# A change to a kernel

A Trainium2 kernel in raw Bass. Each change is traced through the code before it is run; then its result is given, and at the end why.

## The inputs

From the reference program:

~~~python
D_MODEL = 1024
BATCH = 1
SEQ = 512
DEPTH = 2
CHUNK = 128
A_GROUPS = 4
A_GROUP_DIM = 128
A_WIDTH = A_GROUPS * A_GROUP_DIM
DIL_WINDOWS = (128, 512, 2048)
DIL_RATES = (1, 4, 16)
N_DIL = 3
B_HEADS = 8
B_HEAD_DIM = 64
B_WIDTH = B_HEADS * B_HEAD_DIM
ROPE_DIM = B_HEAD_DIM // 4
ROPE_THETA = 500000.0
C_WIDTH = 512
C_KERNEL = 31
D_WIDTH = 512
D_KERNEL = 3
D_FF = -(-8 * D_MODEL // (3 * 256)) * 256
EPS = 1e-6
NEG_INF = -1e30
AB_IN = 2 * A_WIDTH + 3 * N_DIL * B_HEADS * B_HEAD_DIM
AB_OUT = A_WIDTH + B_WIDTH
CD_IN = 2 * C_WIDTH + 3 * D_WIDTH
CD_OUT = C_WIDTH + D_WIDTH
N_AB = (DEPTH + 1) // 2
N_CD = DEPTH // 2
kernel_name = 'hybrid_gmlp_dilattn_conformer_shortconv'
_drawn_inputs = setup_inputs
def setup_inputs(seed: int = 0) -> dict:
    key = jax.random.key(seed)
    ks = jax.random.split(key, 24)
    f32 = jnp.float32
    def nrm(k, shape, scale):
        return jax.random.normal(k, shape, f32) * scale
    def gain(k, shape):
        return 1.0 + 0.05 * jax.random.normal(k, shape, f32)
    return {
        'x': jax.random.normal(ks[0], (BATCH, SEQ, D_MODEL), f32),
        'ab_norm_g': gain(ks[1], (N_AB, D_MODEL)),
        'ab_w_in': nrm(ks[2], (N_AB, D_MODEL, AB_IN), D_MODEL ** -0.5),
        'sgu_norm_g': gain(ks[3], (N_AB, A_WIDTH)),
        'sgu_norm_b': nrm(ks[4], (N_AB, A_WIDTH), 0.02),
        'sgu_w': nrm(ks[5], (N_AB, A_GROUPS, CHUNK, CHUNK), 0.5 * CHUNK ** -0.5),
        'sgu_bias': gain(ks[6], (N_AB, A_GROUPS, CHUNK)),
        'q_norm_g': gain(ks[7], (N_AB, N_DIL, B_HEAD_DIM)),
        'k_norm_g': gain(ks[8], (N_AB, N_DIL, B_HEAD_DIM)),
        'ab_w_out': nrm(ks[9], (N_AB, AB_OUT, D_MODEL), AB_OUT ** -0.5),
        'cd_norm_g': gain(ks[10], (N_CD, D_MODEL)),
        'cd_w_in': nrm(ks[11], (N_CD, D_MODEL, CD_IN), D_MODEL ** -0.5),
        'conv_c_w': nrm(ks[12], (N_CD, C_KERNEL, C_WIDTH), C_KERNEL ** -0.5),
        'conv_c_b': nrm(ks[13], (N_CD, C_WIDTH), 0.02),
        'c_ln_g': gain(ks[14], (N_CD, C_WIDTH)),
        'c_ln_b': nrm(ks[15], (N_CD, C_WIDTH), 0.02),
        'conv_d_w': nrm(ks[16], (N_CD, D_KERNEL, D_WIDTH), D_KERNEL ** -0.5),
        'cd_w_out': nrm(ks[17], (N_CD, CD_OUT, D_MODEL), CD_OUT ** -0.5),
        'ffn_norm_g': gain(ks[18], (DEPTH, D_MODEL)),
        'ffn_w_gate': nrm(ks[19], (DEPTH, D_MODEL, D_FF), D_MODEL ** -0.5),
        'ffn_w_up': nrm(ks[20], (DEPTH, D_MODEL, D_FF), D_MODEL ** -0.5),
        'ffn_w_down': nrm(ks[21], (DEPTH, D_FF, D_MODEL), D_FF ** -0.5),
    }
def setup_inputs(seed=0):
    import zlib
    import numpy as np
    out = dict(_drawn_inputs(seed))
    spreads = {}
    factors = {'sgu_norm_g': 5.646,
     'sgu_norm_b': 26.966,
     'q_norm_g': 8.0,
     'k_norm_g': 8.0,
     'conv_c_b': 4.637,
     'c_ln_g': 3.362,
     'c_ln_b': 8.0,
     'sgu_bias': 3.072}
    for name, (base, spread) in spreads.items():
        noise = np.random.default_rng([zlib.crc32(name.encode()), seed]).standard_normal(out[name].shape)
        drawn = base * np.exp(spread * noise) if base else spread * noise
        out[name] = __import__('jax').numpy.asarray(drawn.astype(out[name].dtype))
    for name, factor in factors.items():
        out[name] = (out[name] * factor).astype(out[name].dtype)
    return out
~~~

## The kernel

This version passes the check below. Parts that the changes do not touch are left out, as marked.

~~~python
from contextlib import ExitStack
import concourse.bass as bass
from concourse import mybir
F32 = mybir.dt.float32
F32R = mybir.dt.float32r
I32 = mybir.dt.int32
ALU = mybir.AluOpType
ACT = mybir.ActivationFunctionType
P = 128
T = 512
D = 1024
KD = D // P
FF = 2816
NF = FF // P
TB = T // P
HALF = NF // 2
PAIRS = 4
NB_SLOTS = 9
A_SLOTS = 8
AB_SLOTS = A_SLOTS + NB_SLOTS * PAIRS + NB_SLOTS
GU_SLOTS = 2 * NF
DN_SLOTS = 2 * KD
CD_SLOTS = 20
CDO_SLOTS = 8
C_TAPS = 31
D_TAPS = 3
KEYS = T + 2 * P
EPS = 1e-6
# ... lines 29 to 31 left out
S_FFN0 = AB_SLOTS
S_DN0 = S_FFN0 + GU_SLOTS
S_CD = S_DN0 + DN_SLOTS
S_FFN1 = S_CD + CD_SLOTS + CDO_SLOTS
S_DN1 = S_FFN1 + GU_SLOTS
V_QK = 0
V_AB, V_F0, V_CD, V_F1 = 6, 14, 22, 30
V_CW = 38
V_CB = V_CW + 4 * C_TAPS
V_LG = V_CB + 4
V_LB = V_LG + 4
V_DW = V_LB + 4
V_N = V_DW + 4 * D_TAPS
C_ID = 0
# ... lines 46 to 50 left out
MISC = 2
SC = 3
PT = 5
OB = 7
STAT, BC = 7, 6
def build(nc, x_cls, x_nat, w_ab, w_dn0, w_cd, w_dn1, vecs_d, consts_d, rows_d, sguw_d, masks_d, rope_d, out):
    with ExitStack() as ctx:
        def alloc(c, name, shape, dt=F32):
            return c.enter_context(nc.sbuf_tensor(name, shape, dt))
        def sem(name):
            return ctx.enter_context(nc.semaphore(name))
        xres = alloc(ctx, "xres", [P, KD, T])
        xg_hi = alloc(ctx, "xg_hi", [P, KD, T], F32R)
        xg_lo = alloc(ctx, "xg_lo", [P, KD, T], F32R)
# ... lines 65 to 67 left out
        sq_acc = alloc(ctx, "sq_acc", [P, T])
        sq_buf = alloc(ctx, "sq_buf", [P, 2, T])
        tmp = alloc(ctx, "tmp", [P, 2, T])
        vecs = alloc(ctx, "vecs", [P, V_N])
# ... lines 72 to 82 left out
        ident = consts[:, C_ID:C_ID + P]
        with ExitStack() as ab:
# ... lines 85 to 91 left out
            with ExitStack() as a:
                vg = alloc(a, "vg", [P, 4, T])
# ... lines 94 to 104 left out
        with ExitStack() as ffn:
            h_hi = alloc(ffn, "h_hi", [P, NF, T], F32R)
            h_lo = alloc(ffn, "h_lo", [P, NF, T], F32R)
            g_act = alloc(ffn, "g_act", [P, 2, T])
        with ExitStack() as cd:
            ccat_hi = alloc(cd, "ccat_hi", [P, KD, T], F32R)
            ccat_lo = alloc(cd, "ccat_lo", [P, KD, T], F32R)
            c_in = alloc(cd, "c_in", [P, 4, T])
            c_acc = alloc(cd, "c_acc", [P, 4, T])
            c_gate = alloc(cd, "c_gate", [P, 2, T])
            c_sig = alloc(cd, "c_sig", [P, 2, T])
# ... lines 116 to 126 stand in the diff
        dve = sem("dve")
        xh_ready, xg_ready, sq_ready, sq_used = sem("xh_ready"), sem("xg_ready"), sem("sq_ready"), sem("sq_used")
        stat_ready, rstd_tok, bc_ready, rstd_ready = (
            sem(n) for n in ("stat_ready", "rstd_tok", "bc_ready", "rstd_ready"))
        a_lin, gelu_done, sguw_masked, vt_ready, ln_ready, mix_ready, cat_f, cat_h, cat_l = (
            sem(n) for n in ("a_lin", "gelu_done", "sguw_masked", "vt_ready", "ln_ready", "mix_ready",
                             "cat_f", "cat_h", "cat_l"))
        qkv_used, qk_cur_ready = sem("qkv_used"), sem("qk_cur_ready")
        scores_ready, scores_used, exp_done, probs_ready, pt_ready, pt_out, pv_done = (
            sem(n) for n in ("scores_ready", "scores_used", "exp_done", "probs_ready", "pt_ready", "pt_out",
                             "pv_done"))
        misc_ready, misc_used, rq_ready = sem("misc_ready"), sem("misc_used"), sem("rq_ready")
        out_ready, out_used = sem("out_ready"), sem("out_used")
        up_used, lin_ready, silu_done, h_f, h_h, h_ready, dn_used = (
# ... lines 141 to 146 stand in the diff
            return raw[:, (s % 3) * KD * P:(s % 3 + 1) * KD * P]
        def raw_late(q, tiles):
            return raw[:, (q % 4) * HALF * P:((q % 4) * HALF + tiles) * P]
        def hi_lo_ab(s):
            o = (s % 3) * 16 * P
            return split[:, o:o + KD * P], split[:, o + KD * P:o + 2 * KD * P]
        def hi_lo_late(q, tiles):
            o = (q % 2) * 22 * P
            return split[:, o:o + tiles * P], split[:, o + tiles * P:o + 2 * tiles * P]
# ... lines 156 to 161 left out
        def _(sp):
            def load(dst, src, s_):
                sp.dma_start(dst, src).then_inc(s_, 16)
# ... lines 165 to 177 stand in the diff
            with sp.Fori(1, 6) as i:
                for b in range(3):
                    sp.wait_ge(lo_ready, 3 * i + (b - 2))
                    slot(w_ab, 3 * i + b, raw_ab(b), raw3[b])
            sp.wait_ge(xg_ready, KD)
            sp.wait_ge(sq_used, KD)
# ... lines 184 to 211 left out
        def _(pool):
# ... lines 213 to 215 left out
            def lo_part(s, src, hi_lo):
                hi, lo = hi_lo
                pool.wait_ge(hi_ready, s + 1)
                pool.tensor_tensor(lo, src, hi.bitcast(F32), ALU.subtract).then_inc(lo_ready, 1)
            with pool.Fori(0, 17) as i:
                for b in range(3):
# ... lines 222 to 254 stand in the diff
                if s >= 3:
                    act.wait_ge(slot_done, s - 2)
                act.activation(hi_lo_ab(s)[0], raw_ab(s), ACT.Copy).then_inc(hi_ready, 1)
                act.wait_ge(a_lin, j + 1)
                dst = vg[:, j, :] if j < 4 else u[:, j - 4, :]
                act.activation(natural(dst), classes(tmp[:, j % 2, :]), ACT.Gelu).then_inc(gelu_done, 1)
# ... lines 261 to 274 left out
            def pair_stage(st, attn, proj=True):
                for j in range(NB_SLOTS):
# ... lines 277 to 280 left out
                    if attn and j < 8:
                        attention_softmax(j, n)
                    if not (isinstance(st, int) and s + 2 >= AB_SLOTS):
                        act.wait_ge(raw3[(j + 1) % 3], 16 * (3 * st + (S_PAIR + j + 2) // 3 + 1))
# ... lines 285 to 291 stand in the diff
                        bank = MISC if j == 8 else j % 2
                        if j < 6:
                            if attn:
                                act.wait_ge(qk_cur_ready, 6 * st)
                            act.activation(qk_next[:, j, :], ps[:, bank, :], ACT.Copy)
                            if j >= 2:
                                act.wait_ge(misc_ready, misc_ssq(st, j // 2 - 1, attn))
# ... lines 299 to 303 left out
                        else:
                            if j == 6 and attn:
                                act.wait_ge(misc_ready, misc_base(st, attn) + 3)
                            act.activation(v_raw[:, j - 6, :], ps[:, bank, :], ACT.Copy).then_inc(qkv_used, 1)
                if attn:
                    concat_hi(st + 3, 4 + st, tmp[:, 0, :])
            pair_stage(0, False)
# ... lines 311 to 330 stand in the diff
                    for h in range(2):
                        f = 2 * i + (f0 + h)
                        act.wait_ge(lin_ready, f + 1)
                        act.activation(g_act[:, 0, :], tmp[:, 0, :], ACT.Silu).then_inc(silu_done, 1)
                        for e in range(2):
                            b = 2 * h + e + 3
                            tiles = next_tiles if last and b >= 4 else KD
                            hi_late(4 * i + (s0 + b), b % 4, tiles, 64 * 0 + 16 * (i + (q0 // 4 + b // 4 + 1)))
                            if e == 0:
                                act.wait_ge(h_f, f + 1)
                                dst = h_hi[:, f - f0, :] if isinstance(i, int) else \
                                    h_hi[:, bass.ds(2 * i + h, 1), :].rearrange("p a t -> p (a t)")
                                act.activation(dst, g_act[:, 1, :], ACT.Copy).then_inc(h_h, 1)
                n = GU_SLOTS // 4
# ... lines 345 to 368 stand in the diff
                    n_cat += 1
                if q == 21:
                    for i in range(4):
                        act.wait_ge(xc_ready, i + 1)
                        act.wait_ge(sq_used, 3 * KD + i - 1)
                        act.activation(sq_buf[:, i % 2, :], c_acc[:, i, :], ACT.Square).then_inc(sq_ready, 1)
                if q == 22:
                    for i in range(4):
                        act.wait_ge(cn_ready, i + 1)
                        act.activation(c_in[:, i, :], c_acc[:, i, :], ACT.Silu, scale=vecs[:, V_LG + i:V_LG + i + 1],
                                       bias=vecs[:, V_LB + i:V_LB + i + 1]).then_inc(csilu_done, 1)
# ... lines 380 to 394 stand in the diff
        def _(pe):
            def passes(out_, hi, lo, t, m_hi, m_lo, first, last):
                w_hi, w_lo = hi[:, t * P:(t + 1) * P], lo[:, t * P:(t + 1) * P]
                pe.matmul(out_, w_hi, m_hi, start=first, stop=False)
                pe.matmul(out_, w_hi, m_lo, start=False, stop=False)
                return pe.matmul(out_, w_lo, m_hi, start=False, stop=last)
            def project(s, hi_lo, bank, act_hi, act_lo, kts=range(KD), ready=None):
                pe.wait_ge(lo_ready, s + 1)
                for t, k in enumerate(kts):
                    if ready is not None:
                        pe.wait_ge(ready[0], ready[1] + k + 1)
                    last = passes(ps[:, bank, :], *hi_lo, t, act_hi[:, k, :], act_lo[:, k, :], t == 0,
                                  t == len(kts) - 1)
                last.then_inc(slot_done, 1)
            def norm_sums(which, mean_col):
                pe.wait_ge(sq_used, (8, 16, 24, 28, 36)[which - 1])
                for r in range(TB):
                    last = pe.matmul(ps[:, STAT, r:r + 1], sq_acc[:, r * P:(r + 1) * P],
                                     consts[:, mean_col:mean_col + 1], start=True, stop=True)
                last.then_inc(stat_ready, 1)
            def norm_spread(which):
                pe.wait_ge(rstd_tok, which)
                for r in range(TB):
                    last = pe.transpose(ps[:, BC, r * P:(r + 1) * P],
                                        rstd_t[:, r:r + 1].to_broadcast([P, P]), ident)
                last.then_inc(bc_ready, 1)
# ... lines 421 to 432 stand in the diff
                rows_ = slice(64 * h, 64 * h + 64)
                cls = slice(r * P, (r + 1) * P)
                if j:
# ... lines 436 to 440 left out
            def turn(n):
                pe.wait_ge(probs_ready, n + 1)
                for c in range(KEYS // P):
                    last = pe.transpose(probsT[:, c * P:(c + 1) * P], prob[:, c * P:(c + 1) * P], ident)
                last.then_inc(pt_ready, 1)
            def weigh(j, n):
# ... lines 447 to 449 left out
                for c, (g, blk) in enumerate(blocks):
                    last = pe.matmul(ps[64 * h:64 * h + 64, OB, r * P:(r + 1) * P],
# ... lines 452 to 472 left out
            def head_spread(b, t, k, st):
                misc_done_before(k)
                pe.wait_ge(rq_ready, 3 * st + b + 1)
                for r in range(TB):
                    c = (t * TB + r) * 2
                    last = pe.transpose(ps[:, MISC, r * P:(r + 1) * P],
                                        wide[:, c * 64:(c + 2) * 64], ident)
                last.then_inc(misc_ready, 1)
            def pair_stage(st, attn, proj=True):
                base = misc_base(st, attn)
                nv = 3 if attn else 0
                for j in range(NB_SLOTS):
# ... lines 485 to 495 left out
                    if attn and j == 1:
                        turn_v(2, st, base + 2)
                    if proj:
                        if j in (2, 4, 6):
                            head_sums(j // 2 - 1, base + nv + 3 * (j // 2 - 1), st)
# ... lines 501 to 513 stand in the diff
                            pe.wait_ge(qkv_used, 9 * st + j - 1)
# ... lines 515 to 521 stand in the diff
                            pe.wait_ge(qkv_used, 9 * st)
                        else:
# ... lines 524 to 535 stand in the diff
                            for c in range(TB):
                                last = pe.matmul(ps[:, SC + g, c * P:(c + 1) * P], vg[:, c, g * P:(g + 1) * P],
                                                 sguw[:, g, :], start=True, stop=True)
                            last.then_inc(mix_ready, 1)
                    if attn and j >= 1:
# ... lines 541 to 552 left out
            for n in range(KD):
                pe.wait_ge(out_used, max(KD, 6 + n))
                last = passes(ps[:, n % 3, :], hi, lo, n, cat_hi[:, KD - 1, :], cat_lo[:, KD - 1, :], True, True)
                last.then_inc(out_ready if n < KD - 1 else slot_done, 1)
            def gate_up(s0, q0, f0, which):
                def body(i, first):
                    for b in range(4):
                        if not first:
                            pe.wait_ge(up_used if b % 2 else lin_ready, 2 * i + (f0 + b // 2 - 1))
                        elif b == 0:
# ... lines 563 to 569 stand in the diff
                    body(i, False)
            xg_base = {2: KD, 3: 2 * KD, 4: 3 * KD}
            norm_index = {2: 2, 3: 3, 4: 5}
            def down(s1, f0, n0):
                def body(i, first):
                    for b in range(4):
                        bank = 4 + b // 2
# ... lines 577 to 588 stand in the diff
                body(0, True)
                with pe.Fori(1, DN_SLOTS // 4) as i:
                    body(i, False)
            gate_up(S_FFN0, 0, 0, 2)
            down(S_DN0, 0, 0)
            e = 0
            pe.wait_ge(dn_used, KD)
            for q in range(CD_SLOTS):
                if e >= 6:
# ... lines 598 to 604 stand in the diff
                q = CD_SLOTS + m
                hi, lo = hi_lo_late(q, KD)
                pe.wait_ge(lo_ready, S_CD + q + 1)
                for n in range(2):
                    pe.wait_ge(cd_used, e - 5)
                    for t in range(4):
                        last = passes(ps[:, e % 6, :], hi, lo, 4 * n + t, ccat_hi[:, 4 * half + t, :],
                                      ccat_lo[:, 4 * half + t, :], t == 0, t == 3)
                    if n == 0:
                        last.then_inc(cdo_ready, 1)
# ... lines 615 to 621 stand in the diff
                last.then_inc(mean_ready, 1)
            pe.wait_ge(ccat_l, 4)
            out_slot(0, 1)
# ... lines 625 to 636 left out
        def _(v):
            order = [0, 0]
            def link(ins, fence=True):
                order[1] += 1
                ins.then_inc(dve, 1)
                if fence:
                    v.wait_ge(dve, order[0] + order[1])
            def gate():
                link(v.memset(gate_cell[:], 0.0), fence=False)
            def rsqrt(n):
                m, y, t, h = (z[:, 0:n] for z in (st_m, st_y, st_t, st_h))
                link(v.tensor_scalar(t.bitcast(I32), m.bitcast(I32), 1, None, ALU.logical_shift_right), fence=False)
                link(v.tensor_scalar(h, m, -0.5, None, ALU.mult))
                link(v.tensor_scalar(y.bitcast(I32), t.bitcast(I32), -1.0, MAGIC, ALU.mult, ALU.add))
                for _ in range(3):
# ... lines 652 to 663 stand in the diff
                rsqrt(TB)
                v.tensor_copy(rstd_t[:], st_y[:, 0:TB]).then_inc(rstd_tok, 1)
                if spread:
                    v.wait_ge(bc_ready, which)
# ... lines 668 to 694 stand in the diff
                gate()
                v.tensor_tensor_reduce(out=sm[:], in0=scores, in1=masks[:, j % TB, :], scale=-0.125, scalar=BIG,
                                       op0=ALU.add, op1=ALU.min, accum_out=nmax[:, j % 2:j % 2 + 1])\
# ... lines 698 to 706 left out
            def head_factors(b, k):
# ... lines 708 to 710 left out
                for t in range(2):
                    ins = v.tensor_tensor(m4[:, t, :, :],
# ... lines 713 to 715 left out
                ins = v.tensor_scalar(st_m[:, 0:16], st_m[:, 0:16], EPS, None, ALU.add)
# ... lines 717 to 753 left out
            def pair_stage(st, attn, proj=True):
                base = misc_base(st, attn)
                nv = 3 if attn else 0
                for j in range(NB_SLOTS):
# ... lines 758 to 773 left out
                    if proj and j in (3, 5, 7):
                        rotate((j - 3) // 2)
                    if attn and j == 0:
                        v_out(1, base + 1)
# ... lines 778 to 784 stand in the diff
                        if j == 0:
                            v.wait_ge(xnat_loaded, 16)
                        v.tensor_tensor(xres[:, j, :], xres[:, j, :], ps[:, j % 2, :], ALU.add).then_inc(out_used, 1)
                if proj:
# ... lines 789 to 810 left out
            def gmlp_gate():
                for g in range(4):
# ... lines 813 to 816 left out
                    bias = rows[:, 2, g * P:(g + 1) * P].unsqueeze(1).to_broadcast([P, TB, P])
# ... lines 818 to 831 left out
            with v.Fori(1, PAIRS) as st:
                order[0], order[1] = (st - 1) * per + start, 0
                pair_stage(st, True)
                assert order[1] == per, order[1]
            order[0], order[1] = 0, start + 3 * per
            pair_stage(PAIRS, True, proj=False)
# ... lines 838 to 844 stand in the diff
                        f = 2 * i + (f0 + h)
                        v.wait_ge(slot_done, 4 * i + (s0 + 2 * h + 1))
                        scaled(tmp[:, 0, :], 2 * h).then_inc(lin_ready, 1)
                        v.wait_ge(slot_done, 4 * i + (s0 + 2 * h + 2))
                        scaled(tmp[:, 1, :], 2 * h + 1).then_inc(up_used, 1)
                        v.wait_ge(up_used, f + 1)
                        v.wait_ge(silu_done, f + 1)
                        v.tensor_tensor(g_act[:, 1, :], g_act[:, 0, :], tmp[:, 1, :], ALU.mult).then_inc(h_f, 1)
# ... lines 853 to 892 stand in the diff
                scaled(tmp[:, i % 2, :], (2 * i) % 6).then_inc(cd_used, 1)
                v.wait_ge(slot_done, S_CD + 2 * i + 2)
                if i >= 2:
# ... lines 896 to 902 stand in the diff
                v.wait_ge(slot_done, S_CD + b + 1)
                scaled(tmp[:, 0, :], b % 6).then_inc(cd_used, 1)
                conv_steps(CONV_STEP, 4)
                v.wait_ge(slot_done, S_CD + b + 2)
                scaled(tmp[:, 1, :], (b + 1) % 6).then_inc(cd_used, 1)
                v.wait_ge(cd_used, b + 2)
# ... lines 909 to 925 left out
            def add_out(m):
                nonlocal e
                for n in range(2):
                    if n == 0:
                        v.wait_ge(cdo_ready, m + 1)
                    else:
                        v.wait_ge(slot_done, S_CD + CD_SLOTS + m + 1)
# ... lines 933 to 945 stand in the diff
            v.wait_ge(bc_ready, 4)
            for i in range(4):
                v.tensor_tensor(c_acc[:, i, :], c_acc[:, i, :], ps[:, BC, :], ALU.mult).then_inc(cn_ready, 1)
            for i in range(4):
# ... lines 950 to 960 stand in the diff
CONV_EARLY = 10
CONV_STEP = 6
def misc_base(st, attn):
    return 9 + 12 * (st - 1) if attn else 0
# ... lines 965 to 969 left out
def kernel(**inputs):
# ... lines 971 to 977 left out
    def slot(w, c, ks=k8):
        return _tiles(w, [c] * len(ks), ks)
# ... lines 980 to 996 left out
    def down(layer):
        w = a["ffn_w_down"][layer]
        return np.stack([slot(w, 128 * n, list(range(HALF * h, HALF * h + HALF))) for n in range(8) for h in range(2)])
    w_ab = np.stack(slots + gate_up(0))
# ... lines 1001 to 1012 left out
    x_cls = np.ascontiguousarray(x.reshape(128, KD, 128, 4).transpose(0, 1, 3, 2).reshape(128, KD, T))
# ... lines 1014 to 1021 left out
    vecs = np.concatenate(qk + [cols(a["ab_norm_g"][0]), cols(a["ffn_norm_g"][0]), cols(a["cd_norm_g"][0]),
                                cols(a["ffn_norm_g"][1]), taps(a["conv_c_w"][0]), cols(a["conv_c_b"][0]),
                                cols(a["c_ln_g"][0]), cols(a["c_ln_b"][0]), taps(a["conv_d_w"][0])], axis=1)
# ... lines 1025 to 1056 left out
    for name in arrays:
        arrays[name] = np.ascontiguousarray(arrays[name])
        args.append(nc.dram_tensor(name, arrays[name].shape, _mybir.dt.float32, kind="ExternalInput").ap())
# ... lines 1060 to 1064 left out
~~~

## The check

Each version is built for the chip and then run in the instruction-level simulator with its race detector on. The run must end, and the outputs must be finite and agree with the reference within bounds. A version can fail by a data race, a semaphore race, a deadlock, NaN or inf, wrong values, a read of memory that it has not written, or a refusal by the build. The simulator fills memory that was never written with NaN and refuses most reads of bytes that still belong to an earlier tile. The race detector takes semaphore waits and drains, with what follows from them, as order. Queue order serves between TensorE's matmuls and transposes, except in the row-tile case below; on another engine it does not order a compute instruction's write after an earlier compute instruction's read, whatever the distance. It also counts as data races, when nothing orders them, two engines on one PSUM bank and 32-partition quadrant, reads included; two matmuls from different row tiles of one tiling mode into one bank and quadrant; and two Pool instructions in which different Q7 cores both read or both write the same 16 partitions, the cores being counted from each operand's start partition. A wait on an engine's compute instruction covers its earlier compute instructions. Most reads of SBUF or PSUM bytes last written under another tensor's name are refused, padding included.

## Change 1, to the kernel above

~~~diff
--- before.py
+++ after.py
@@ -116,11 +116,13 @@
             d_y = alloc(cd, "d_y", [P, 2, T])
             d_z = alloc(cd, "d_z", [P, 2, T])
             d_out = alloc(cd, "d_out", [P, 2, T])
+            prods = alloc(cd, "prods", [P, 3, T])
         ps = ctx.enter_context(nc.psum_tensor("ps", [P, 8, T], F32))
         scores = ps[:, SC:SC + 2, :].rearrange("p b t -> p (b t)")[:, 0:KEYS]
         probsT = ps[:, PT:PT + 2, :].rearrange("p b t -> p (b t)")[:, 0:KEYS]
-        x_loaded, xnat_loaded, const_loaded, a_loaded, rope_loaded, masks_loaded = (
-            sem(n) for n in ("x_loaded", "xnat_loaded", "const_loaded", "a_loaded", "rope_loaded", "masks_loaded"))
+        x_loaded = [sem(f"x_loaded_{k}") for k in range(KD)]
+        vecs_loaded, xnat_loaded, const_loaded, a_loaded, rope_loaded, masks_loaded = (
+            sem(n) for n in ("vecs_loaded", "xnat_loaded", "const_loaded", "a_loaded", "rope_loaded", "masks_loaded"))
         raw3 = [sem(f"raw3_{i}") for i in range(3)]
         raw4 = [sem(f"raw4_{i}") for i in range(4)]
         hi_ready, lo_ready, slot_done = sem("hi_ready"), sem("lo_ready"), sem("slot_done")
@@ -141,6 +143,7 @@
             sem(n) for n in ("up_used", "lin_ready", "silu_done", "h_f", "h_h", "h_ready", "dn_used"))
         cd_used, cgate_act, ccat_f, ccat_h, ccat_l, conv, mean_ready, xc_ready = (
             sem(n) for n in ("cd_used", "cgate_act", "ccat_f", "ccat_h", "ccat_l", "conv", "mean_ready", "xc_ready"))
+        c_ready, prod_ready, prod_added = sem("c_ready"), sem("prod_ready"), sem("prod_added")
         cn_ready, csilu_done, cdo_ready, stored = (
             sem(n) for n in ("cn_ready", "csilu_done", "cdo_ready", "stored"))
         def raw_ab(s):
@@ -165,13 +168,14 @@
             def slot(dram, index, dst, s_):
                 load(dst, dram[index, :, :] if isinstance(index, int) else
                      dram[bass.ds(index, 1), :, :].rearrange("a p n -> p (a n)"), s_)
-            load(vecs[:], vecs_d, const_loaded)
             slot(w_ab, 0, raw_ab(0), raw3[0])
+            load(vecs[:], vecs_d, vecs_loaded)
             for k in range(KD):
-                load(xres[:, k, :], x_cls[:, k, :], x_loaded)
+                load(xres[:, k, :], x_cls[:, k, :], x_loaded[k])
+                if k in (3, 7):
+                    s = k // 4 + 1
+                    slot(w_ab, s, raw_ab(s), raw3[s])
             load(consts[:], consts_d, const_loaded)
-            for s in (1, 2):
-                slot(w_ab, s, raw_ab(s), raw3[s])
             load(sguw[:], sguw_d, a_loaded)
             load(rows[:], rows_d, a_loaded)
             load(rope[:], rope_d, rope_loaded)
@@ -222,33 +226,55 @@
                     lo_part(3 * i + b, raw_ab(b), hi_lo_ab(b))
             for s in (51, 52):
                 lo_part(s, raw_ab(s), hi_lo_ab(s))
-            for start, n, tiles in ((S_FFN0, GU_SLOTS, KD), (S_DN0, DN_SLOTS, HALF),
-                                    (S_CD, CD_SLOTS + CDO_SLOTS + GU_SLOTS, KD), (S_DN1, DN_SLOTS, HALF)):
+            def lo_phase(start, n, tiles):
                 with pool.Fori(0, n // 4) as i:
                     for b in range(4):
                         lo_part(4 * i + (start + b), raw_late(b, tiles), hi_lo_late(b, tiles))
+            lo_phase(S_FFN0, GU_SLOTS, KD)
+            lo_phase(S_DN0, DN_SLOTS, HALF)
+            d = 1
+            for q in range(20):
+                lo_part(S_CD + q, raw_late(q, KD), hi_lo_late(q, KD))
+                for _ in range(2 if q >= 3 else 0):
+                    if d < C_TAPS:
+                        pool.wait_ge(prod_ready, d + 1)
+                        if d > 1:
+                            pool.wait_ge(prod_added, d - 1)
+                        pool.tensor_tensor(c_acc[:, 0, d:T], c_acc[:, 0, d:T], prods[:, d % 3, 0:T - d], ALU.add)\
+                            .then_inc(prod_added, 1)
+                        d += 1
+            assert d == C_TAPS
+            lo_phase(S_CD + 20, CDO_SLOTS + GU_SLOTS, KD)
+            lo_phase(S_DN1, DN_SLOTS, HALF)
         @block.scalar
         def _(act):
             def hi_late(s, q, tiles, fills):
                 act.wait_ge(raw4[q % 4], fills)
                 act.wait_ge(slot_done, s - 1)
                 act.activation(hi_lo_late(q, tiles)[0], raw_late(q, tiles), ACT.Copy).then_inc(hi_ready, 1)
-            def norm_tiles(which, col):
-                for k in range(KD):
-                    if which == 0:
-                        act.wait_ge(x_loaded, 16 * KD)
-                    act.activation(xg_hi[:, k, :], xres[:, k, :], ACT.Identity,
-                                   scale=vecs[:, col + k:col + k + 1]).then_inc(xh_ready, 1)
-                for k in range(KD):
-                    m = KD * which + k
-                    if m >= 2:
-                        act.wait_ge(sq_used, m - 1)
-                    act.activation(sq_buf[:, k % 2, :], xres[:, k, :], ACT.Square).then_inc(sq_ready, 1)
-            act.wait_ge(const_loaded, 32)
-            for s in range(2):
+            def dyn(z, k):
+                if isinstance(k, int):
+                    return z[:, k, :]
+                return z[:, bass.ds(k, 1), :].rearrange("p a t -> p (a t)")
+            def x_hi(k, col):
+                gain = vecs[:, col + k:col + k + 1] if isinstance(k, int) else vecs[:, bass.ds(k + col, 1)]
+                act.activation(dyn(xg_hi, k), dyn(xres, k), ACT.Identity, scale=gain).then_inc(xh_ready, 1)
+            def x_square(k, h, m):
+                if not isinstance(m, int) or m >= 2:
+                    act.wait_ge(sq_used, m - 1)
+                act.activation(sq_buf[:, h, :], dyn(xres, k), ACT.Square).then_inc(sq_ready, 1)
+            def first_hi(s):
                 act.wait_ge(raw3[s], 16)
                 act.activation(hi_lo_ab(s)[0], raw_ab(s), ACT.Copy).then_inc(hi_ready, 1)
-            norm_tiles(0, V_AB)
+            first_hi(0)
+            act.wait_ge(vecs_loaded, 16)
+            for k in range(KD):
+                act.wait_ge(x_loaded[k], 16)
+                x_hi(k, V_AB)
+                if k == 4:
+                    first_hi(1)
+            for k in range(KD):
+                x_square(k, k % 2, k)
             for j in range(A_SLOTS):
                 s = j + 2
                 act.wait_ge(raw3[s % 3], 16 * (s // 3 + 1))
@@ -285,7 +311,7 @@
                         act.wait_ge(slot_done, s)
                         act.activation(hi_lo_ab(j + 1)[0], raw_ab(j + 1), ACT.Copy).then_inc(hi_ready, 1)
                     if proj:
-                        if not attn and j == 4:
+                        if not attn and j == 6:
                             for g in range(4):
                                 concat_hi(g, g + 1, tmp[:, g % 2, :])
                         act.wait_ge(slot_done, s + 1)
@@ -311,20 +337,13 @@
             with act.Fori(1, PAIRS) as st:
                 pair_stage(st, True)
             pair_stage(PAIRS, True, proj=False)
-            def ffn(layer, s0, which, col, q0, f0):
-                for q in range(2):
-                    hi_late(s0 + q, q, KD, 16 * ((q0 + q) // 4 + 1))
-                if which is not None:
-                    for k in range(KD):
-                        act.wait_ge(x_final[which], x_count[which] + k + 1)
-                        act.activation(xg_hi[:, k, :], xres[:, k, :], ACT.Identity,
-                                       scale=vecs[:, col + k:col + k + 1]).then_inc(xh_ready, 1)
-                    for k in range(KD):
-                        m = KD * which + k
-                        act.wait_ge(sq_used, m - 1)
-                        act.activation(sq_buf[:, k % 2, :], xres[:, k, :], ACT.Square).then_inc(sq_ready, 1)
-            x_final = {1: out_used, 2: dn_used, 3: cd_used}
-            x_count = {1: 8, 2: 0, 3: 28}
+            hi_late(S_FFN0, 0, KD, 16)
+            for k in range(KD):
+                act.wait_ge(out_used, KD + k + 1)
+                x_hi(k, V_F0)
+            hi_late(S_FFN0 + 1, 1, KD, 16)
+            for k in range(KD):
+                x_square(k, k % 2, KD + k)
             def gate_up(s0, q0, f0, next_tiles):
                 hi_late(s0 + 2, 2, KD, 16 * (q0 // 4 + 1))
                 def body(i, last):
@@ -345,24 +364,56 @@
                 with act.Fori(0, n - 1) as i:
                     body(i, False)
                 body(n - 1, True)
-            def down(s1, q1):
+            def down(s1, q1, col=None, m0=0):
+                def body(i, last):
+                    for b in range(3, 7):
+                        tiles = HALF if b == 3 or not last else KD
+                        if b == 3 or not last or col is not None:
+                            hi_late(4 * i + (s1 + b), b % 4, tiles, 16 * (i + (q1 // 4 + b // 4 + 1)))
+                        if col is not None and b in (3, 5):
+                            n = 2 * i + (b - 3) // 2
+                            act.wait_ge(dn_used, n + 1)
+                            x_hi(n, col)
+                            x_square(n, (b - 3) // 2, n + m0)
+                        if last and b == 5:
+                            break
                 with act.Fori(0, DN_SLOTS // 4 - 1) as i:
-                    for b in range(3, 7):
-                        hi_late(4 * i + (s1 + b), b % 4, HALF, 16 * (i + (q1 // 4 + b // 4 + 1)))
-                hi_late(s1 + DN_SLOTS - 1, 3, HALF, 16 * (q1 // 4 + DN_SLOTS // 4))
-            ffn(0, S_FFN0, 1, V_F0, 0, 0)
+                    body(i, False)
+                body(DN_SLOTS // 4 - 1, True)
             gate_up(S_FFN0, 0, 0, HALF)
-            down(S_DN0, GU_SLOTS)
+            down(S_DN0, GU_SLOTS, V_CD, 2 * KD)
             q_cd = GU_SLOTS + DN_SLOTS
-            ffn(1, S_CD, 2, V_CD, q_cd, 0)
-            n_sig = n_cat = 0
+            n_cat = 0
+            products = [0]
+            def pool_tap():
+                d = products[0]
+                if d == C_TAPS:
+                    return
+                w = V_CW + C_TAPS - 1 - d
+                if d == 0:
+                    act.wait_ge(c_ready, 1)
+                    act.activation(c_acc[:, 0, :], c_in[:, 0, :], ACT.Identity, scale=vecs[:, w:w + 1],
+                                   bias=vecs[:, V_CB:V_CB + 1]).then_inc(prod_ready, 1)
+                else:
+                    if d > 3:
+                        act.wait_ge(prod_added, d - 3)
+                    act.activation(prods[:, d % 3, :], c_in[:, 0, :], ACT.Identity, scale=vecs[:, w:w + 1])\
+                        .then_inc(prod_ready, 1)
+                products[0] += 1
             for q in range(CD_SLOTS + CDO_SLOTS):
                 if q < 8 and q % 2:
                     i = q // 2
                     act.wait_ge(cd_used, 2 * i + 2)
                     act.activation(c_sig[:, i % 2, :], c_gate[:, i % 2, :], ACT.Sigmoid).then_inc(cgate_act, 1)
-                if q + 2 < CD_SLOTS + CDO_SLOTS:
-                    hi_late(S_CD + q + 2, (q + 2) % 4, KD, 16 * ((q_cd + q + 2) // 4 + 1))
+                hi_late(S_CD + q + 2, (q + 2) % 4, KD, 16 * ((q_cd + q + 2) // 4 + 1))
+                if 1 <= q < 17:
+                    for _ in range(2):
+                        pool_tap()
+                if q >= 24:
+                    for k in (2 * (q - 24), 2 * (q - 24) + 1):
+                        act.wait_ge(cd_used, 28 + k + 1)
+                        x_hi(k, V_F1)
+                        x_square(k, k % 2, 3 * KD + 4 + k)
                 if 8 <= q < 20 and (q - 8) % 3 == 2:
                     act.wait_ge(ccat_f, n_cat + 1)
                     act.activation(ccat_hi[:, 4 + n_cat, :], d_out[:, n_cat % 2, :], ACT.Copy).then_inc(ccat_h, 1)
@@ -380,15 +431,6 @@
                         act.wait_ge(csilu_done, i + 1)
                         act.activation(ccat_hi[:, i, :], c_in[:, i, :], ACT.Copy).then_inc(ccat_h, 1)
             q_f1 = q_cd + CD_SLOTS + CDO_SLOTS
-            for q in range(2):
-                hi_late(S_FFN1 + q, q, KD, 16 * ((q_f1 + q) // 4 + 1))
-            for k in range(KD):
-                act.wait_ge(cd_used, 28 + k + 1)
-                act.activation(xg_hi[:, k, :], xres[:, k, :], ACT.Identity,
-                               scale=vecs[:, V_F1 + k:V_F1 + k + 1]).then_inc(xh_ready, 1)
-            for k in range(KD):
-                act.wait_ge(sq_used, 3 * KD + 4 + k - 1)
-                act.activation(sq_buf[:, k % 2, :], xres[:, k, :], ACT.Square).then_inc(sq_ready, 1)
             gate_up(S_FFN1, q_f1, NF, HALF)
             down(S_DN1, q_f1 + GU_SLOTS)
         @block.tensor
@@ -421,12 +463,12 @@
             def norm(which, mean_col=C_1024):
                 norm_sums(which, mean_col)
                 norm_spread(which)
-            pe.wait_ge(const_loaded, 32)
             for j in range(A_SLOTS):
-                if j >= 2:
-                    pe.wait_ge(a_lin, j - 1)
-                project(j, hi_lo_ab(j), j % 2, xg_hi, xg_lo, ready=(xg_ready, 0) if j == 0 else None)
-                if j == 0:
+                if j >= 5:
+                    pe.wait_ge(a_lin, j - 4)
+                project(j, hi_lo_ab(j), j % 5, xg_hi, xg_lo, ready=(xg_ready, 0) if j == 0 else None)
+                if j == 2:
+                    pe.wait_ge(const_loaded, 16)
                     norm(1)
             def score(j, n):
                 h, r = divmod(j, TB)
@@ -501,13 +543,6 @@
                         if j in (3, 5, 7):
                             b = (j - 3) // 2
                             head_spread(b, 1, base + nv + 3 * b + 2, st)
-                        if not attn and j == 0:
-                            pe.wait_ge(gelu_done, 4)
-                            for c in range(TB):
-                                for g in range(4):
-                                    last = pe.transpose(ps[:, SC + c, g * P:(g + 1) * P],
-                                                        vg[:, g, c * P:(c + 1) * P], ident)
-                                last.then_inc(vt_ready, 1)
                         if j == 8:
                             misc_done_before(base + nv + 9)
                         elif j >= 2:
@@ -515,7 +550,7 @@
                         elif attn:
                             pe.wait_ge(qkv_used, 9 * st - 3 + j + 1)
                         else:
-                            pe.wait_ge(a_lin, A_SLOTS - 1 + j)
+                            pe.wait_ge(a_lin, 6 + j)
                         project(s, hi_lo_ab(S_PAIR + j), MISC if j == 8 else j % 2, xg_hi, xg_lo)
                     if not proj and j < 8:
                         if j < 2:
@@ -524,12 +559,20 @@
                             pe.wait_ge(out_used, j - 1)
                         project(s, hi_lo_ab(S_PAIR + j), j % 2, cat_hi, cat_lo, kts=range(KD - 1),
                                 ready=(cat_l, 0) if j == 0 else None)
+                    if proj and not attn and j == 0:
+                        pe.wait_ge(gelu_done, 4)
+                        pe.wait_ge(a_lin, A_SLOTS)
+                        for c in range(TB):
+                            for g in range(4):
+                                last = pe.transpose(ps[:, SC + c, g * P:(g + 1) * P],
+                                                    vg[:, g, c * P:(c + 1) * P], ident)
+                            last.then_inc(vt_ready, 1)
                     if attn and j == 0:
                         turn_v(1, st, base + 1)
                     if proj and j in (2, 4, 6):
                         b = j // 2 - 1
                         head_spread(b, 0, base + nv + 3 * b + 1, st)
-                    if proj and not attn and j == 3:
+                    if proj and not attn and j == 5:
                         pe.wait_ge(ln_ready, 4)
                         pe.wait_ge(sguw_masked, 1)
                         for g in range(4):
@@ -563,7 +606,7 @@
                             pe.wait_ge(*((out_used, 2 * KD) if which == 2 else (cd_used, CD_SLOTS + 2 * CDO_SLOTS)))
                         project(4 * i + (s0 + b), hi_lo_late(b, KD), b, xg_hi, xg_lo,
                                 ready=(xg_ready, xg_base[which]) if first and b == 0 else None)
-                        if first and b == 0:
+                        if first and b == 2:
                             norm(norm_index[which])
                 body(0, True)
                 with pe.Fori(1, GU_SLOTS // 4) as i:
@@ -577,12 +620,12 @@
                         hi, lo = hi_lo_late(b, HALF)
                         s_ = 4 * i + (s1 + b)
                         pe.wait_ge(lo_ready, s_ + 1)
-                        if first and b == 0:
-                            pe.wait_ge(h_ready, f0 + NF)
                         if not first and b % 2 == 0:
                             pe.wait_ge(dn_used, 2 * i + (n0 + b // 2 - 1))
                         for t in range(HALF):
                             k = (b % 2) * HALF + t
+                            if first and b < 2:
+                                pe.wait_ge(h_ready, f0 + k + 1)
                             last = passes(ps[:, bank, :], hi, lo, t, h_hi[:, k, :], h_lo[:, k, :], k == 0,
                                           k == NF - 1)
                         last.then_inc(slot_done, 1)
@@ -598,7 +641,7 @@
                     pe.wait_ge(cd_used, e - 5)
                 project(S_CD + q, hi_lo_late(q, KD), e % 6, xg_hi, xg_lo, ready=(xg_ready, 2 * KD) if q == 0 else None)
                 e += 1
-                if q == 0:
+                if q == 3:
                     norm(3)
             def out_slot(m, half):
                 nonlocal e
@@ -615,7 +658,8 @@
                     e += 1
                 last.then_inc(slot_done, 1)
             def channel_mean():
-                pe.wait_ge(conv, 4 * C_TAPS)
+                pe.wait_ge(conv, 3 * C_TAPS)
+                pe.wait_ge(prod_added, C_TAPS - 1)
                 for i in range(4):
                     last = pe.matmul(ps[:, BC, :], consts[:, C_AVG:C_AVG + P], c_acc[:, i, :], start=(i == 0),
                                      stop=(i == 3))
@@ -652,12 +696,16 @@
                     link(v.tensor_tensor(t, y, y, ALU.mult))
                     link(v.tensor_tensor(t, t, h, ALU.mult))
                     link(v.scalar_tensor_tensor(out=y, in0=t, scalar=1.5, in1=y, op0=ALU.add, op1=ALU.mult))
-            def norm_lo(which, col):
-                for k in range(KD):
-                    v.wait_ge(xh_ready, KD * which + k + 1)
-                    v.scalar_tensor_tensor(out=xg_lo[:, k, :], in0=xres[:, k, :], scalar=vecs[:, col + k:col + k + 1],
-                                           in1=xg_hi[:, k, :].bitcast(F32), op0=ALU.mult, op1=ALU.subtract)\
-                        .then_inc(xg_ready, 1)
+            def dyn(z, k):
+                if isinstance(k, int):
+                    return z[:, k, :]
+                return z[:, bass.ds(k, 1), :].rearrange("p a t -> p (a t)")
+            def x_lo(k, col, count):
+                gain = vecs[:, col + k:col + k + 1] if isinstance(k, int) else vecs[:, bass.ds(k + col, 1)]
+                v.wait_ge(xh_ready, count)
+                v.scalar_tensor_tensor(out=dyn(xg_lo, k), in0=dyn(xres, k), scalar=gain,
+                                       in1=dyn(xg_hi, k).bitcast(F32), op0=ALU.mult, op1=ALU.subtract)\
+                    .then_inc(xg_ready, 1)
             def norm_finish(which, spread=True):
                 v.wait_ge(stat_ready, which)
                 link(v.tensor_scalar(st_m[:, 0:TB], ps[:, STAT, 0:TB], EPS, None, ALU.add))
@@ -668,27 +716,27 @@
                     v.tensor_copy(rstd_b[:], ps[:, BC, :]).then_inc(rstd_ready, 1)
                     v.wait_ge(rstd_ready, rstd_count[which])
             rstd_count = {1: 1, 2: 2, 3: 3, 5: 4}
-            def norm(which, index, col, sq_first):
-                norm_lo(which, col)
-                add_squares_done(KD, sq_first)
-                norm_finish(index)
-            def add_squares_done(count, first):
-                for k in range(count):
-                    v.wait_ge(sq_ready, first + k + 1)
-                    src = sq_buf[:, k % 2, :]
-                    ins = v.tensor_copy(sq_acc[:], src) if k == 0 else v.tensor_tensor(sq_acc[:], sq_acc[:], src, ALU.add)
-                    ins.then_inc(sq_used, 1)
-                    v.wait_ge(sq_used, first + k + 1)
+            def add_square(h, m, restart=False):
+                v.wait_ge(sq_ready, m + 1)
+                if restart:
+                    v.tensor_copy(sq_acc[:], sq_buf[:, h, :]).then_inc(sq_used, 1)
+                else:
+                    v.wait_ge(sq_used, m)
+                    v.tensor_tensor(sq_acc[:], sq_acc[:], sq_buf[:, h, :], ALU.add).then_inc(sq_used, 1)
             def scaled(dst, bank):
                 return v.tensor_tensor(dst, ps[:, bank, :], rstd_b[:], ALU.mult)
-            v.wait_ge(const_loaded, 32)
-            norm(0, 1, V_AB, 0)
+            v.wait_ge(vecs_loaded, 16)
+            for k in range(KD):
+                x_lo(k, V_AB, k + 1)
+            for k in range(KD):
+                add_square(k % 2, k, restart=(k == 0))
+            norm_finish(1)
             link(v.tensor_tensor(rstd_t2[:], rstd_t[:], rstd_t[:], ALU.mult))
             for j in range(A_SLOTS):
                 v.wait_ge(slot_done, j + 1)
                 if j >= 2:
                     v.wait_ge(gelu_done, j - 1)
-                scaled(tmp[:, j % 2, :], j % 2).then_inc(a_lin, 1)
+                scaled(tmp[:, j % 2, :], j % 5).then_inc(a_lin, 1)
             def scores_to_softmax(j, n):
                 v.wait_ge(masks_loaded, 16)
                 v.wait_ge(scores_ready, n + 1)
@@ -778,7 +826,7 @@
                     if proj and j in (2, 4, 6):
                         b = j // 2 - 1
                         head_scale(b, 0, base + nv + 3 * b + 1)
-                    if proj and not attn and j == 4:
+                    if proj and not attn and j == 6:
                         gmlp_gate()
                     if not proj and j < 8:
                         v.wait_ge(slot_done, S_PAIR + 9 * st + j + 1)
@@ -838,7 +886,11 @@
             for n in range(KD):
                 v.wait_ge(*((out_ready, n + 1) if n < KD - 1 else (slot_done, AB_SLOTS)))
                 v.tensor_tensor(xres[:, n, :], xres[:, n, :], ps[:, n % 3, :], ALU.add).then_inc(out_used, 1)
-            v.wait_ge(out_used, 2 * KD)
+                if n >= 1:
+                    x_lo(n - 1, V_F0, KD + n)
+            x_lo(KD - 1, V_F0, 2 * KD)
+            for k in range(KD):
+                add_square(k % 2, KD + k, restart=(k == 0))
             def gate_up(s0, f0):
                 with v.Fori(0, NF // 2) as i:
                     for h in range(2):
@@ -853,40 +905,40 @@
                         v.wait_ge(h_h, f + 1)
                         hi, lo = (z[:, bass.ds(2 * i + h, 1), :].rearrange("p a t -> p (a t)") for z in (h_hi, h_lo))
                         v.tensor_tensor(lo, g_act[:, 1, :], hi.bitcast(F32), ALU.subtract).then_inc(h_ready, 1)
-            def down(s1, n0):
+            def down(s1, n0, col=None, m0=0):
+                if col is not None:
+                    link(v.memset(sq_acc[:], 0.0))
                 with v.Fori(0, KD // 2) as i:
                     for h in range(2):
                         v.wait_ge(slot_done, 4 * i + (s1 + 2 * h + 2))
-                        x_ = xres[:, bass.ds(2 * i + h, 1), :].rearrange("p a t -> p (a t)")
+                        x_ = dyn(xres, 2 * i + h)
                         v.tensor_tensor(x_, x_, ps[:, 4 + h, :], ALU.add).then_inc(dn_used, 1)
-            norm(1, 2, V_F0, KD)
+                        if col is not None:
+                            x_lo(2 * i + h, col, 2 * i + (m0 + h + 1))
+                            add_square(h, 2 * i + (m0 + h))
+            norm_finish(2)
             gate_up(S_FFN0, 0)
-            down(S_DN0, 0)
-            v.wait_ge(dn_used, KD)
-            norm(2, 3, V_CD, 2 * KD)
-            taps = [0]
-            plan = []
-            for pair in (0, 2):
-                for d in range(C_TAPS):
-                    plan += [(pair, d), (pair + 1, d)]
+            down(S_DN0, 0, V_CD, 2 * KD)
+            norm_finish(3)
+            steps = {i: [] for i in range(1, 4)}
             def conv_steps(count, ready):
-                while count and taps[0] < len(plan):
-                    i, d = plan[taps[0]]
-                    if i >= ready:
+                while count:
+                    open_ = [i for i in range(1, ready) if len(steps[i]) < C_TAPS]
+                    if not open_:
                         return
+                    i = min(open_, key=lambda t: steps[t][-1] if steps[t] else -1)
+                    d = len(steps[i])
                     w = V_CW + i * C_TAPS + C_TAPS - 1 - d
-                    k = taps[0]
-                    if k >= 2:
-                        v.wait_ge(conv, k - 1)
                     if d == 0:
                         ins = v.tensor_scalar(c_acc[:, i, :], c_in[:, i, :], vecs[:, w:w + 1],
                                               vecs[:, V_CB + i:V_CB + i + 1], ALU.mult, ALU.add)
                     else:
+                        v.wait_ge(conv, steps[i][-1])
                         ins = v.scalar_tensor_tensor(out=c_acc[:, i, d:T], in0=c_in[:, i, 0:T - d],
                                                      scalar=vecs[:, w:w + 1], in1=c_acc[:, i, d:T], op0=ALU.mult,
                                                      op1=ALU.add)
                     ins.then_inc(conv, 1)
-                    taps[0] += 1
+                    steps[i].append(sum(map(len, steps.values())) + 1)
                     count -= 1
             for i in range(4):
                 v.wait_ge(slot_done, S_CD + 2 * i + 1)
@@ -896,7 +948,8 @@
                     v.wait_ge(cgate_act, i - 1)
                 scaled(c_gate[:, i % 2, :], (2 * i + 1) % 6).then_inc(cd_used, 1)
                 v.wait_ge(cgate_act, i + 1)
-                link(v.tensor_tensor(c_in[:, i, :], tmp[:, i % 2, :], c_sig[:, i % 2, :], ALU.mult))
+                v.tensor_tensor(c_in[:, i, :], tmp[:, i % 2, :], c_sig[:, i % 2, :], ALU.mult).then_inc(c_ready, 1)
+                v.wait_ge(c_ready, i + 1)
                 conv_steps(CONV_EARLY if i >= 1 else 0, i + 1)
             for i in range(4):
                 b = 8 + 3 * i
@@ -933,13 +986,14 @@
                     t = 2 * (m % 4) + n
                     v.tensor_tensor(xres[:, t, :], xres[:, t, :], ps[:, e % 6, :], ALU.add).then_inc(cd_used, 1)
                     e += 1
-            conv_steps(len(plan), 4)
+            conv_steps(3 * C_TAPS, 4)
             add_out(0)
             add_out(1)
             v.wait_ge(mean_ready, 1)
             for i in range(4):
                 v.tensor_tensor(c_acc[:, i, :], c_acc[:, i, :], ps[:, BC, :], ALU.subtract).then_inc(xc_ready, 1)
-            add_squares_done(4, 3 * KD)
+            for i in range(4):
+                add_square(i % 2, 3 * KD + i, restart=(i == 0))
             add_out(2)
             norm_finish(4, spread=False)
             add_out(3)
@@ -950,11 +1004,14 @@
                 v.wait_ge(ccat_h, 4 + i + 1)
                 v.tensor_tensor(ccat_lo[:, i, :], c_in[:, i, :], ccat_hi[:, i, :].bitcast(F32), ALU.subtract)\
                     .then_inc(ccat_l, 1)
-            v.wait_ge(cd_used, CD_SLOTS + 8)
             for m in range(4, 8):
+                v.wait_ge(cd_used, e - 7)
                 add_out(m)
-            v.wait_ge(cd_used, CD_SLOTS + 16)
-            norm(3, 5, V_F1, 3 * KD + 4)
+                for k in (2 * m - 8, 2 * m - 7):
+                    x_lo(k, V_F1, 3 * KD + k + 1)
+                for k in (2 * m - 8, 2 * m - 7):
+                    add_square(k % 2, 3 * KD + 4 + k, restart=(k == 0))
+            norm_finish(5)
             gate_up(S_FFN1, NF)
             down(S_DN1, KD)
 LOOP_STEPS = 8 * 2 + 3 * (2 + 12 + 5)
~~~

### Trace

1. Hunks in order.
 - Allocation: `prods` [P,3,T] joins the `cd` scope. `x_loaded` becomes eight semaphores, and `vecs_loaded`, `c_ready`, `prod_ready`, `prod_added` are new.
 - SP: loads are reordered, with slots 1 and 2 after x tiles 3 and 7.
 - Pool: `lo_phase` is factored out, and the CD phase adds conv taps for group 0.
 - ACT: `x_hi`, `x_square`, `first_hi`; the start-up order; `concat_hi` at j == 6; FFN0 entry; `down` with folded norm work; the CD loop with `pool_tap`, FFN1 norm work and an unconditional `hi_late`.
 - PE: phase A banks `j % 5` with `norm(1)` at j == 2; transposes after project 0 of stage 0; mix at j == 5; `norm` at b == 2 in `gate_up`; per-tile `h_ready` waits; `norm(3)` at q == 3; the `channel_mean` wait.
 - DVE: `x_lo`, `add_square`; the out loop; `down`; conv for groups 1 to 3; `c_ready`; the tail with FFN1 norm work.

2. Loads. Each `x_loaded[k]` takes one DMA of 16, and ACT waits `x_loaded[k], 16`. The Trainium skill says that only the full 16 means the data landed, so one semaphore per tile is exact. DVE reads xres in `x_lo` after `xh_ready`, which ACT raises after that wait. `vecs` is covered by `vecs_loaded` on ACT and DVE. PE waits `const_loaded, 16` before `norm(1)` reads `consts`; the identity transposes come later. Whether left-out lines wait on `const_loaded` is not visible.

3. Does phase A starve with `norm(1)` at j == 2?
 - PE projects slots 0, 1, 2 and needs `lo_ready` 3, hence three hi conversions.
 - ACT makes hi 0 and hi 1 in the prologue. Hi 2 comes at loop j = 0, where `s = 2` skips the slot wait, and it comes before `act.wait_ge(a_lin, j + 1)`.
 - All eight squares precede the loop. So PE reaches `norm_sums`, DVE gets `stat_ready` 1, and `a_lin` follows. This turns.
 - Banks: slot 5 uses bank 0 and waits a_lin 1; slot 7 uses bank 2 and waits a_lin 3. STAT 7 and BC 6 stay apart from banks 0 to 4.

4. Stage 0. Project 0 writes bank 0 and waits `6 + 0`, which is slot 5's read of bank 0. Project 1 waits 7, which is slot 6's read of bank 1. The transposes write banks 3 to 6 after `a_lin, A_SLOTS`, which covers slots 3 and 4. MISC bank 2, last read for slot 7, is covered by that same wait, since head sums come at j = 2.
 Mix at PE j = 5 precedes the gate at DVE j = 6. ACT at j = 6 blocks on `concat_hi` after already issuing the hi for j + 2, and PE j = 6 needs `qkv_used` no higher than 6 (head sums 6, project 5), given by ACT up to j = 5. DVE's j = 6 head scale can therefore be served. The layer-norm lines are left out; moving their consumers later does not tighten them.

5. FFN0 entry. DVE at n runs the add, then `x_lo(n - 1, V_F0, KD + n)`; ACT's `x_hi(k)` waits `out_used` KD+k+1. For n = 1, xh_ready 9 comes from k = 0 after out_used 9. For k = 7, 16 matches 16.
 `hi_late(S_FFN0 + 1)` waits slot_done 53, which precedes out_used 16. The restart copy into `sq_acc` follows PE's read through `stat_ready` 1.

6. `gate_up` with norm at b == 2: are three hi slots available without the norm's result? FFN0 slots 0 and 1 come from the entry code, and `hi_late(s0 + 2, 2, ...)` stands before `body`, which is where ACT first waits `lin_ready` 1. PE therefore projects slots 0 to 2, runs the norm, and DVE's `scaled` releases ACT, which then makes slot 3. It closes because slot 3 is not needed before the norm.

7. `down` with col. Middle trip i = 1: ACT b = 3 makes slot 7, waits dn_used 3, then does `x_hi(2)` and `x_square(2, 0, 18)`, which waits sq_used 17. DVE's `x_lo` waits xh_ready 2+17 = 19 and adds m = 18 after sq_ready 19. Counts agree.
 PE slots 0 and 1 take h tiles one by one with `f0 + k + 1`, up to 22. `sq_acc` is cleared by a fenced memset after `norm_finish(2)`.
 Last trip, i = 3: b = 3 makes down slot 15, b = 4 makes S_DN0+16 = S_CD+0, b = 5 makes S_CD+1, then `if last and b == 5: break`. Exactly two CD slots are converted when `down` ends.

8. CD entry, in the manner of step 6: how many hi slots exist before ACT first needs the norm's result?
 - ACT q = 0: no sigmoid; `hi_late(S_CD + 2, ...)` waits slot_done S_CD+1, given by project 0. Slots 0, 1, 2 are ready.
 - ACT q = 1: `if q < 8 and q % 2` holds with i = 0, so `act.wait_ge(cd_used, 2 * i + 2)`, that is cd_used 2, stands before `hi_late(S_CD + 3, ...)`.
 - `cd_used` is first raised by DVE's `scaled(tmp[:, i % 2, :], (2 * i) % 6).then_inc(cd_used, 1)` and its gate partner. Both stand after `norm_finish(3)`, since DVE runs `down(S_DN0, 0, V_CD, 2 * KD)` and then `norm_finish(3)`.
 - `norm_finish(3)` begins with `v.wait_ge(stat_ready, which)`, that is 3. The third `stat_ready` is raised by PE's `norm_sums(3)` inside `norm(3)`.
 - PE calls it under `if q == 3`, after `project(S_CD + q, ...)` for q = 3. That project begins with `pe.wait_ge(lo_ready, s + 1)`, which is S_CD+4.
 - Pool raises lo_ready to S_CD+4 only in `lo_part(S_CD + 3, ...)`, after `pool.wait_ge(hi_ready, S_CD + 4)`.
 - That hi is the one ACT would make at q = 1, behind cd_used 2.
 The ring is ACT (cd_used 2), DVE (stat_ready 3), PE (lo_ready S_CD+4), Pool (hi_ready S_CD+4), ACT.

9. Can anything break the ring? A second producer of S_CD+3 would: `down`'s last body stops at b == 5, and the only other `hi_late` reaching it is the loop's q = 1 trip. An earlier `cd_used` would too: every printed increment lies in DVE's CD code after `norm_finish(3)`. An earlier `stat_ready` 3 is absent, since `norm(1)` and FFN0's norm give 1 and 2. The old code had `if q == 0: norm(3)`, which needed only slot 0. The wait is structural, not a matter of timing.

10. Remaining places, briefly.
 - Conv taps: Pool's tap d waits `prod_ready` d+1 and `prod_added` d-1; ACT rewrites `prods[d % 3]` after prod_added d-3. Index d-3 was read by that add, so this is consistent.
 - ACT calls `pool_tap` for q from 1 to 16, 32 calls for 31 taps; Pool places two per slot from q = 3 to 19, 34 chances for 30.
 - `channel_mean` waits 93 conv steps and 30 adds.
 - FFN1 squares use m = 28 + k after sq_used m-1, consistent.
 - `prods` adds 6 KiB to the `cd` scope; the total cannot be formed here.
 None of these runs before the ring closes.

11. Weighing. No race or bad read is found in the printed lines before the CD phase. The ring of step 8 holds on every schedule, since each engine waits on a semaphore whose only remaining incrementer lies behind the next engine's wait. The forecast is that the run stops at the start of the CD phase, with ACT at cd_used 2 and PE at lo_ready S_CD+4.

Verdict before the run: it deadlocks (chance of passing: 3 in 100).

### Result

The version deadlocked.

~~~text
DeadlockException: Deadlock detected!
simulate(): machine quiescent with 55 timeline(s) still parked — deadlock:
  core 0 I-1245: parked on SemWait { wait: SyncWait { sync_type: semaphore, id: 163, ant_name: Some("cd_used"), wait_mode: sem_ge_imm, wait_value: Some(2), wait_reg: None }, receive_overhead_ns: 8 }
  core 0 I-3748: parked on SemWait { wait: SyncWait { sync_type: semaphore, id: 122, ant_name: Some("lo_ready"), wait_mode: sem_ge_imm, wait_value: Some(117), wait_reg: None }, receive_overhead_ns: 29 }
~~~

## Trying a fix

Step 8 found this ring. The `cd_used` wait for 2 is ACT's at q = 1; the `lo_ready` wait for 117 is S_CD+4 with S_CD = 113, in the q = 3 project ahead of `norm(3)`. The message names no engine and prints two of 55 parked timelines.

~~~diff
--- before.py
+++ after.py
@@ -642,5 +642,5 @@
                 project(S_CD + q, hi_lo_late(q, KD), e % 6, xg_hi, xg_lo, ready=(xg_ready, 2 * KD) if q == 0 else None)
                 e += 1
-                if q == 3:
+                if q == 2:
                     norm(3)
             def out_slot(m, half):
~~~

Slots S_CD to S_CD+2 need no `cd_used`, so `norm(3)` after q = 2 is reached, DVE raises `cd_used` to 2 and ACT makes slot S_CD+3. Banks 0 to 2 stay clear of BC and STAT, and `sq_used` 24 comes from `down`. The patch adds no wait. What remains is the unrun code behind the ring: Pool's taps, the FFN1 norm work in the tail, and left-out lines. Their printed counts close, so a pass is likely. Chance of passing: 86 in 100.

The patched version passed the check.

The pass confirms that `norm(3)` after the third CD projection breaks the ring, and that the taps and the FFN1 tail behind it run (the patched version was not run on a chip). The patch cures the fault and adds no wait. It gives up one of the three projections that the change put ahead of the norm beyond slot 0. By the code, moving `hi_late` ahead of the sigmoid block would also open the ring; no run tested that.

## Why change 1 failed

The deciding rule, from the code, is that the increment each wait still lacks lies behind the next engine's wait, round to the first. Before the change the same scalar-engine order was harmless, because `norm(3)` ran at `if q == 0:`, when slots 0 and 1 were already converted. A chip would hang too: the Trainium skill's page on debugging hangs lists unsatisfiable semaphore waits as a cause.

The trace in hindsight. Step 8 decided it, and step 9 rightly excluded a second producer of slot S_CD+3 and an earlier `cd_used`.

The first run bears out steps 3, 4, 6 and 7 only so far: it reached the CD phase, so the earlier waits did turn. The patched version then ran what step 10 looked at, the taps, `channel_mean`, the FFN1 squares and the space for `prods`, and passed. Steps 2 and 4 named left-out lines, and the verdict did not rest on them. The message shows two members of the ring; the others are inferred from the code.

To carry over. When a normalisation is moved behind more projections, count how many weight slots the converting engine can prepare before it first waits on a result that needs that normalisation.
